# A change to a kernel

A Trainium2 kernel in raw Bass. Each change is traced through the code before it is run; then its result is given, and at the end why.

## The inputs

From the reference program:

~~~python
D_MODEL = 1024
BATCH = 1
SEQ = 256
DEPTH = 2
HEAD_DIM = 64
ROPE_THETA = 10000.0
LN_EPS = 1e-5
A_HEADS = 8
IDX_HEADS = 8
IDX_DIM = 32
DSA_TOPK = 256
DSA_QBLOCK = 128
B_HEADS = 8
B_GROUPS = ((128, 1), (512, 4), (2048, 16))
B_QBLOCK = 128
C_HEADS = 8
MOBA_BLOCK = 256
MOBA_TOPK = 3
MOBA_QCHUNK = 32
N_EXPERTS = 64
N_GROUPS = 8
TOPK_GROUPS = 4
TOP_K = 8
EXPERT_DIM = 256
SHARED_DIM = 256
ROUTED_SCALE = 2.5
ALPHA = (2 * DEPTH) ** 0.25
BETA = (8 * DEPTH) ** -0.25
IN_WIDTHS = (A_HEADS * HEAD_DIM, HEAD_DIM, HEAD_DIM, IDX_HEADS * IDX_DIM, IDX_DIM, IDX_HEADS,
             B_HEADS * HEAD_DIM, B_HEADS * HEAD_DIM, B_HEADS * HEAD_DIM,
             C_HEADS * HEAD_DIM, C_HEADS * HEAD_DIM, C_HEADS * HEAD_DIM,
             D_MODEL, D_MODEL, D_MODEL)
IN_WIDTH = sum(IN_WIDTHS)
kernel_name = 'hybrid_dsa_dilated_moba_moe_block'
F32 = jnp.float32
_drawn_inputs = setup_inputs
def setup_inputs(seed: int = 0) -> dict:
    key = jax.random.key(seed)
    ks = jax.random.split(key, 24)
    D, L = D_MODEL, DEPTH
    nrm = lambda k, shape, s: jax.random.normal(k, shape, F32) * s
    return {
        'x': nrm(ks[0], (BATCH, SEQ, D), 1.0),
        'c': nrm(ks[1], (BATCH, D), 1.0),
        'ada_w': nrm(ks[2], (L, D, 6 * D), 0.1 * D ** -0.5),
        'ada_b': nrm(ks[3], (L, 6 * D), 0.01),
        'w_in': nrm(ks[4], (L, D, IN_WIDTH), D ** -0.5),
        'ik_norm_g': 1.0 + nrm(ks[5], (L, IDX_DIM), 0.02),
        'ik_norm_b': nrm(ks[6], (L, IDX_DIM), 0.02),
        'w_br_a': nrm(ks[7], (L, A_HEADS * HEAD_DIM, D), (A_HEADS * HEAD_DIM) ** -0.5),
        'w_br_b': nrm(ks[8], (L, B_HEADS * HEAD_DIM, D), (B_HEADS * HEAD_DIM) ** -0.5),
        'w_br_c': nrm(ks[9], (L, C_HEADS * HEAD_DIM, D), (C_HEADS * HEAD_DIM) ** -0.5),
        'w_out': nrm(ks[10], (L, D, D), BETA * D ** -0.5),
        'ln1_g': 1.0 + nrm(ks[11], (L, D), 0.02),
        'ln1_b': nrm(ks[12], (L, D), 0.02),
        'w_router': nrm(ks[13], (L, D, N_EXPERTS), D ** -0.5),
        'router_bias': nrm(ks[14], (L, N_EXPERTS), 0.01),
        'w_gate': nrm(ks[15], (L, N_EXPERTS, D, EXPERT_DIM), D ** -0.5),
        'w_up': nrm(ks[16], (L, N_EXPERTS, D, EXPERT_DIM), D ** -0.5),
        'w_down': nrm(ks[17], (L, N_EXPERTS, EXPERT_DIM, D), BETA * EXPERT_DIM ** -0.5),
        'ws_gate': nrm(ks[18], (L, D, SHARED_DIM), D ** -0.5),
        'ws_up': nrm(ks[19], (L, D, SHARED_DIM), D ** -0.5),
        'ws_down': nrm(ks[20], (L, SHARED_DIM, D), BETA * SHARED_DIM ** -0.5),
        'ln2_g': 1.0 + nrm(ks[21], (L, D), 0.02),
        'ln2_b': nrm(ks[22], (L, D), 0.02),
    }
def setup_inputs(seed=0):
    import zlib
    import numpy as np
    out = dict(_drawn_inputs(seed))
    spreads = {}
    factors = {}
    for name, (base, spread) in spreads.items():
        noise = np.random.default_rng([zlib.crc32(name.encode()), seed]).standard_normal(out[name].shape)
        drawn = base * np.exp(spread * noise) if base else spread * noise
        out[name] = __import__('jax').numpy.asarray(drawn.astype(out[name].dtype))
    for name, factor in factors.items():
        out[name] = (out[name] * factor).astype(out[name].dtype)
    return out
~~~

## The kernel

This version passes the check below. Parts that the changes do not touch are left out, as marked.

~~~python
from contextlib import ExitStack
# ... lines 2 to 7 stand in the diff
P = 128
NEG = -1.0e30
SELECTED = -5.0e29
LIMIT = 64
def build(nc, x, cT, ada_w, adaT_b, ada_b, w_in, ik_gb, w_br_a, w_br_b, w_br_c, w_out, ln_gb,
          w_router, router_bias, w_gate, w_up, w_down, ws_gate, ws_up, ws_down,
          ident_c, perm_c, rope_c, ropei_tok_c, mask_c, before_c, slot_c, out):
    L, D, WIN = w_in.shape
    S = x.shape[0]
    E, F = w_gate.shape[1], w_gate.shape[3]
    DH, IH, ID = 64, 8, 32
    KD = D // P
    KF = F // P
    NT = S // P
    SC = 512
# ... lines 23 to 29 left out
    KALL = sum(KEYS)
    A_Q, A_SMALL, B_Q, B_K, B_V, C_Q, C_K, C_V, G_A = 0, 512, 936, 1448, 1960, 2472, 2984, 3496, 4008
# ... lines 32 to 46 stand in the diff
    NP = E // 2
    with ExitStack() as ctx:
        def sb(name, shape, dt=F32):
            return ctx.enter_context(nc.sbuf_tensor(name, shape, dt))
# ... lines 51 to 61 stand in the diff
        ropei_tok = sb("ropei_tok", [P, 2, NT, ID // 2])
        masks = sb("masks", [P, 3, KALL])
# ... lines 64 to 76 stand in the diff
        esum = sb("esum", [P, 4, NT])
        rden = sb("rden", [P, 4, NT])
# ... lines 79 to 90 stand in the diff
        def part(*shape):
# ... lines 92 to 107 left out
        oT = [part(4, S) for _ in range(3)]
# ... lines 109 to 114 left out
        lg = yacc[:].rearrange("p t d -> p (t d)")[:, 0:4 * KALL].rearrange("p (a n) -> p a n", a=4)
        pT = part(2, KALL)
# ... lines 117 to 132 stand in the diff
        ki_done = sb("ki_done", [P, 1])
# ... lines 134 to 143 left out
            (rbias[:].rearrange("p l e -> p (l e)"), router_bias.rearrange("l e -> (l e)").partition_broadcast(P)),
# ... lines 145 to 151 stand in the diff
        wd_free = sem("wd_free")
# ... lines 153 to 156 left out
        acc_ready = sem("acc_ready")
        mod_done = sem("mod_done")
        mod_read = sem("mod_read")
        xT_done = sem("xT_done")
        uT_ready = sem("uT_ready")
# ... lines 162 to 181 left out
        gb_done = sem("gb_done")
        eg_ready = sem("eg_ready")
        merged_done = sem("merged_done")
# ... lines 185 to 187 left out
        norm_done = sem("norm_done")
        router_done = sem("router_done")
# ... lines 190 to 193 left out
        sh_down = sem("sh_down")
# ... lines 195 to 197 left out
        def per_layer(name):
            return [sem(f"{name}{l}") for l in range(L)]
# ... lines 200 to 210 stand in the diff
        pool_chain = sem("pool_chain")
        out_stored = sem("out_stored")
        class Chain:
            def __init__(self, eng, s):
                self.eng, self.s, self.n, self.turn = eng, s, 0, 0
            def __call__(self, ins):
# ... lines 217 to 236 stand in the diff
                    sp.wait_ge(acc_ready, N_ADA * l + j + 1)
                elif kind in rope_at:
# ... lines 239 to 262 stand in the diff
                elif kind in WIN_AT or kind == "gate":
                    c0 = WIN_AT[kind] if kind in WIN_AT else G_A + j * SC
                    w = SMALL if kind == "small" else SC
# ... lines 266 to 274 stand in the diff
                elif kind == "ln":
# ... lines 276 to 287 stand in the diff
                for m, w in enumerate((w_gate, w_up)):
                    sp.dma_start(experts[:, slot, :, m, :],
                                 w[l, bass.ds(e0, 2)].rearrange("e (p k) c -> p e (k c)", k=KD)).then_inc(gu_landed[slot], 16)
                if used is not None:
                    sp.wait_ge(wd_free, used)
# ... lines 293 to 308 stand in the diff
            sp.wait_ge(norm_done, 2 * L)
            sp.dma_start(out.rearrange("(t p) d -> p t d", p=P), xs[:]).then_inc(out_stored, 16)
            sp.wait_ge(out_stored, 16)
        @block.gpsimd
        def _(pool):
# ... lines 314 to 327 left out
        def _(pe):
            mm = nc.tensor.matmul
# ... lines 330 to 336 left out
            def contract(dst, lhs, rhs, n):
# ... lines 338 to 357 stand in the diff
                    pe.wait_ge(rope_done, NROPE * l + r - 1)
                mm(pb[:, 2 + r % 2, 0:S], perm[:, 1 if r in (5, 6) else 0, :], raw[:, r % 2, :], start=True, stop=True)\
                    .then_inc(perm_done, 1)
            def projections(l):
                r = 0
                for name, blocks in (("qa", 4), ("small", 3), ("qb", 4), ("kb", 4), ("vb", 0), ("qc", 4), ("kc", 4), ("vc", 0)):
                    wait_item(pe, l, (name, 0))
                    w = ring_ap(l, (name, 0)).rearrange("p (k c) -> p k c", k=KD)
                    for b in range(blocks):
                        if r >= 2:
                            pe.wait_ge(raw_ready, NROPE * l + r - 1)
                        if name == "small" and b == 0:
                            for h in range(2):
                                ins = contract(pb[64 * h:64 * h + 64, r % 2, 0:S], lambda k: w[:, k, 0:DH],
                                               lambda k: uT[:, k, :], KD)
                        else:
                            c0 = b * P if name != "small" else 2 * DH + (b - 1) * P
                            ins = contract(pb[:, r % 2, 0:S], lambda k: w[:, k, c0:c0 + P], lambda k: uT[:, k, :], KD)
                        ins.then_inc(proj_done, 1)
                        if r:
                            rotate_half(r - 1, l)
                        r += 1
                    if name in ("small", "vb", "vc"):
                        g = ("small", "vb", "vc").index(name)
                        for t in range(NT):
# ... lines 383 to 385 left out
                            if g == 0:
                                contract(pb[:, 4 + t, 0:DH], lhs, lambda k: w[:, k, DH:2 * DH], KD)
                                ins = contract(pb[:, 4 + t, DH:DH + ID + IH], lhs, lambda k: w[:, k, 384:384 + ID + IH], KD)
# ... lines 389 to 397 stand in the diff
                pe.wait_ge(kiT_ready, l + 1)
                pe.wait_ge(rope_done, NROPE * (l + 1))
# ... lines 400 to 409 left out
            ORDER = [(br, h) for br in (1, 2, 0) for h in range(8)]
# ... lines 411 to 437 left out
            def attention(l):
                for i in range(HC + 3):
# ... lines 440 to 443 left out
                    if 3 <= i:
# ... lines 445 to 465 stand in the diff
                    for t in range(NT):
# ... lines 467 to 474 stand in the diff
                ins.then_inc(router_done, 1)
# ... lines 476 to 508 left out
            def compact(l):
                for k in range(KD):
                    for t in range(NT):
# ... lines 512 to 525 stand in the diff
                    pe.wait_ge(xg0_ready[l], n)
                    pe.wait_ge(gu_landed[slot], landed)
# ... lines 528 to 534 left out
                def turn(n, read):
# ... lines 536 to 554 stand in the diff
                    pe.wait_ge(hgT_ready[l], n)
                    pe.wait_ge(wd_landed[slot], landed)
                    for half in range(2):
                        pe.wait_ge((xg0_ready, xg1_ready)[half][l], bank_read)
# ... lines 559 to 584 left out
            for l in range(L):
                pe.wait_ge(consts_landed, 16 * N_CONSTS)
# ... lines 587 to 596 stand in the diff
                branches(l)
                mix_out(l)
                pe.wait_ge(norm_done, 2 * l + 1)
                transpose_x(2 * l + 1)
                router(l)
                wait_item(pe, l, ("sh_gu", 0))
                w = ring_ap(l, ("sh_gu", 0))
# ... lines 604 to 609 stand in the diff
                crowded = pe.value_load(flag[0:1, 0:1], min_val=0, max_val=1)
# ... lines 611 to 615 left out
        def _(act):
            def cp(dst, src):
                return nc.scalar.copy(dst, src)
# ... lines 619 to 622 left out
            def rotary(l, r):
                act.wait_ge(proj_done, NROPE * l + r + 1)
                if r >= 2:
                    act.wait_ge(rope_done, NROPE * l + r - 1)
                cp(raw[:, r % 2, :], pb[:, r % 2, 0:S]).then_inc(raw_ready, 1)
# ... lines 628 to 647 left out
            def heads_out(l, hp):
                act.wait_ge(pv_done, HC * l + 2 * hp + 2)
                br = (1, 2, 0)[hp // 4]
                cp(oT[br][:, hp % 4, :], pb[:, 4 + hp % 2, 0:S]).then_inc(o_read, 1)
            def all_tokens(l):
                with act.Fori(0, E // 4) as i:
                    for e in range(4):
# ... lines 655 to 657 left out
                        nc.scalar.activation(eh[:], pb[:, 0, :], ACT.Exp, scale=-1.0).then_inc(a_exp[l], 1)
                        if e % 2:
# ... lines 660 to 667 stand in the diff
                def step(i, q, last=False):
                    n = i * 2 + (q + 1)
                    act.wait_ge(gu_free, i * 2 + (NP * l + q + 1))
                    nc.scalar.activation(sig, pb[:, 2, 0:F], ACT.Exp, scale=-1.0).then_inc(sig_ready[l], 1)
                    if not last:
# ... lines 673 to 681 stand in the diff
# ... lines 682 to 685 left out
            for l in range(L):
# ... lines 687 to 695 left out
                for t in range(NT):
                    for h in range(IH):
# ... lines 698 to 700 left out
                        nc.scalar.activation(relu[:, i % 2, 0:KEYS[t]], pb[:, 4 + i % 2, 0:KEYS[t]], ACT.Relu,
                                             scale=float(ID) ** -0.5).then_inc(relu_ready, 1)
# ... lines 703 to 710 left out
                for j in range(NGB):
# ... lines 712 to 718 stand in the diff
                act.wait_ge(sh_gu_done, l + 1)
                nc.scalar.activation(eh[:], pb[:, 0, :], ACT.Exp, scale=-1.0).then_inc(sh_exp, 1)
# ... lines 721 to 727 left out
        def _(dve):
# ... lines 729 to 736 left out
            def mod_evacuate(l, j):
                dve.wait_ge(mod_done, N_ADA * l + j + 1)
# ... lines 739 to 776 stand in the diff
            def rotary(l, r):
                q = 2 if r in (5, 6) else 0
                dve.wait_ge(raw_ready, NROPE * l + r + 1)
                if r:
                    dve.wait_ge(rope_done, NROPE * l + r)
                v.tensor_tensor(ropetmp[:, 0, :], raw[:, r % 2, :], rope[:, q, :], ALU.mult)
                dve.wait_ge(perm_done, NROPE * l + r + 1)
                link(v.tensor_tensor(ropetmp[:, 1, :], pb[:, 2 + r % 2, 0:S], rope[:, q + 1, :], ALU.mult))
                v.tensor_tensor(ROPE_DST[r], ropetmp[:, 0, :], ropetmp[:, 1, :], ALU.add).then_inc(rope_done, 1)
# ... lines 786 to 859 left out
            def sigmoid_den(a, link=link):
                link(v.tensor_scalar(a, a, 1.0, None, ALU.add))
                link(v.reciprocal(a, a))
            def merge(l):
# ... lines 864 to 876 stand in the diff
                for t, half in PARTS:
# ... lines 878 to 957 left out
            def all_tokens(l):
# ... lines 959 to 977 left out
                for t, half in PARTS:
                    o = slice(half * 512, half * 512 + 512)
                    ins = v.tensor_tensor(yacc[:, t, o], yacc[:, t, o], g_bc[:, 1, o], ALU.mult)
# ... lines 981 to 989 stand in the diff
# ... lines 990 to 1005 left out
                def step(i, q, turn=0):
# ... lines 1007 to 1010 left out
                    v.tensor_tensor(h_tok, sig, pb[:, 2, F:2 * F], ALU.mult).then_inc(h_tok_ready[l], 1)
                    if turn < NP - 1:
# ... lines 1013 to 1022 stand in the diff
# ... lines 1023 to 1034 left out
                for t, half in PARTS:
                    o = slice(half * 512, half * 512 + 512)
# ... lines 1037 to 1049 stand in the diff
                        logits(l, i)
# ... lines 1051 to 1070 left out
    P, NEG = 128, np.float32(-1.0e30)
    NT = S // P
# ... lines 1073 to 1095 left out
        count = np.zeros(d.shape, np.int64)
# ... lines 1097 to 1103 left out
def kernel(**inputs):
# ... lines 1105 to 1109 left out
    L, D, KD = g["w_in"].shape[0], g["w_in"].shape[1], 8
# ... lines 1111 to 1126 left out
    for name, a in arrays.items():
        a = _np.ascontiguousarray(a)
        given[f"in_{name}"] = a
        args.append(nc.dram_tensor(f"in_{name}", a.shape, _mybir.dt.from_np(a.dtype), kind="ExternalInput").ap())
# ... lines 1131 to 1134 left out
~~~

## The check

Each version is built for the chip and then run in the instruction-level simulator with its race detector on. The run must end, and the outputs must be finite and agree with the reference within bounds. A version can fail by a data race, a semaphore race, a deadlock, NaN or inf, wrong values, a read of memory that it has not written, or a refusal by the build. The simulator fills memory that was never written with NaN and refuses most reads of bytes that still belong to an earlier tile.

## Change 1, to the kernel above

~~~diff
--- before.py
+++ after.py
@@ -2,6 +2,7 @@
 import concourse.bass as bass
 from concourse import mybir
 F32 = mybir.dt.float32
+F32R = mybir.dt.float32r
 ALU = mybir.AluOpType
 ACT = mybir.ActivationFunctionType
 AX = mybir.AxisListType
@@ -32,15 +33,32 @@
     SMALL = B_Q - A_SMALL
     assert WIN == G_A + 3 * D and D == 1024 and NT == 2 and F == 256
     N_ADA = 6 * D // SC
-    RING = 3
-    items = [("ada", j) for j in range(N_ADA)]
-    items += [("qa", 0), ("small", 0), ("qb", 0), ("kb", 0), ("vb", 0), ("qc", 0), ("kc", 0), ("vc", 0)]
-    for br in range(3):
-        items += [("gate", 2 * br), ("br", br), ("gate", 2 * br + 1)]
-    items += [("wout", 0), ("wout", 1), ("ln", 0), ("sh_gu", 0), ("sh_d", 0), ("ln", 1)]
-    NI = len(items)
-    WAVES = {it: n for n, it in enumerate(items)}
-    DMAS_OF = {"sh_gu": 2, "sh_d": 2, "ln": 2}
+    items = [(0, "ada", j) for j in range(4)]
+    for l in range(L):
+        for n, name in enumerate(("qa", "small", "qb", "kb", "vb", "qc", "kc", "vc")):
+            items += [(l, name, 0), (l, "ada", 4 + n)]
+        for n in range(6):
+            items += [(l, "gate", n), (l, "br", n)]
+            if l < L - 1 and n in (1, 2, 3, 4):
+                items.append((l + 1, "ada", n - 1))
+        items += [(l, "wout", 0), (l, "wout", 1), (l, "ln", 0), (l, "sh_gu", 0), (l, "router", 0), (l, "sh_d", 0),
+                  (l, "ln", 1), (l, "scratch", 0)]
+    UNITS, UNIT = 6, KD * F
+    ONE_UNIT = ("br", "ln", "router", "sh_d", "scratch")
+    N_DMAS = {"sh_gu": 2, "ln": 2, "scratch": 0}
+    start, landed, before_in = {}, {}, {}
+    owner, count, pos = [None] * UNITS, [0] * UNITS, 0
+    for it in items:
+        size = 1 if it[1] in ONE_UNIT else 2
+        if pos + size > UNITS:
+            pos = 0
+        start[it] = pos
+        before_in[it] = {owner[u] for u in range(pos, pos + size)} - {None}
+        for u in range(pos, pos + size):
+            owner[u] = it
+        count[pos] += 16 * N_DMAS.get(it[1], 1)
+        landed[it] = count[pos]
+        pos = (pos + size) % UNITS
     WIN_AT = {"qa": A_Q, "small": A_SMALL, "qb": B_Q, "kb": B_K, "vb": B_V, "qc": C_Q, "kc": C_K, "vc": C_V}
     NROPE, NTOK, NIDX, NGB = 23, 6, NT * IH, 3 * KD
     CAP = 64
@@ -51,11 +69,22 @@
         def sem(name):
             return ctx.enter_context(nc.semaphore(name))
         pb = ctx.enter_context(nc.psum_tensor("pb", [P, 8, 512], F32))
-        ring = sb("ring", [P, RING, KD * SC])
+        ring = sb("ring", [P, UNITS * UNIT])
         experts = sb("experts", [P, 2, 2, 3, KD * F])
         xs = sb("xs", [P, NT, D])
-        uT = sb("uT", [P, KD, S])
-        yacc = sb("yacc", [P, NT, D])
+        with ExitStack() as shared:
+            def fp32(name, shape):
+                return shared.enter_context(nc.sbuf_tensor(name, shape, F32))
+            uT = fp32("uT", [P, KD, S])
+            acc = fp32("acc", [P, 2, SC])
+            yacc = fp32("yacc", [P, NT, D])
+            hbuf = fp32("hbuf", [P, 4 * S])
+            eh = fp32("eh", [P, KF * S])
+            sg = fp32("sg", [P, 2, S])
+        u_half = sb("u_half", [P, 2, NT, KD, P], F32R)
+        y_half = sb("y_half", [P, 2, D], F32R)
+        choose = sb("choose", [P, NT, P], F32R)
+        unchoose = sb("unchoose", [P, 2, S], F32R)
         ident = sb("ident", [P, P])
         perm = sb("perm", [P, 2, P])
         rope = sb("rope", [P, 4, S])
@@ -64,13 +93,11 @@
         CAUSAL, DILATED, INDEXED = 0, 1, 2
         ones = sb("ones", [P, P])
         g_bc = sb("g_bc", [P, 2, D])
-        modT = sb("modT", [P, 4, KD])
+        modT = sb("modT", [P, L, 4, KD])
         adaT_bias = sb("adaT_bias", [P, L, 4, KD])
         ikgb = sb("ikgb", [P, L, 2, ID])
         rbias = sb("rbias", [P, L, E])
         silu_c = sb("silu_c", [P, 3, KD])
-        acc = sb("acc", [P, 2, SC])
-        sg = sb("sg", [P, 2, S])
         small = sb("small", [P, 64])
         stats = sb("stats", [P, 4, 6])
         negmax = sb("negmax", [P, 4, NT])
@@ -79,12 +106,12 @@
         gates = sb("gates", [P, NT, E])
         rt = sb("rt", [P, 5, NT, E])
         top8 = sb("top8", [P, NT, 8, 8])
-        hbuf = sb("hbuf", [P, 4 * S])
+        gate_of = sb("gate_of", [P, 1])
         before = sb("before", [P, P])
         slots = sb("slots", [P, CAP])
         place = sb("place", [P, NT, E])
         flag = sb("flag", [P, 1], mybir.dt.int32)
-        eh = sb("eh", [P, KF * S])
+        weigh = sb("weigh", [P, NT, P])
         powc = sb("powc", [P, 2])
         lend = experts[:, 1].rearrange("p e m n -> p (e m n)")
         at = [0]
@@ -117,16 +144,6 @@
         raw = eh[:].rearrange("p (a n) -> p a n", a=2)
         ropetmp = hbuf[:, 512:1024].rearrange("p (a n) -> p a n", a=2)
         hT = hbuf[:, 0:KF * S].rearrange("p (k n) -> p k n", k=KF)
-        u_tok = uT[:].rearrange("p k n -> p (k n)").rearrange("p (t k c) -> p t k c", t=NT, k=KD)
-        yflat = yacc[:].rearrange("p t d -> p (t d)")
-        xg = yflat[:, 0:D].rearrange("p (k s) -> p k s", k=KD)
-        ysb = yflat[:, D:2 * D]
-        h_tok = hbuf[:, 0:F]
-        hgT = hbuf[:, F:2 * F].rearrange("p (k s) -> p k s", k=KF)
-        choose = hbuf[:, 2 * F:3 * F].rearrange("p (t s) -> p t s", t=NT)
-        weigh = hbuf[:, 3 * F:4 * F].rearrange("p (t s) -> p t s", t=NT)
-        weighT = eh[:].rearrange("p (a n) -> p a n", a=2)
-        sig = sg[:, 0, :]
         ki_rows = sb("ki_rows", [P, NT, ID + IH])
         ki_tmp = sb("ki_tmp", [P, NT, ID])
         ki_prod = sb("ki_prod", [P, 4, NT, ID // 2])
@@ -145,7 +162,7 @@
         ]
         N_CONSTS = len(CONST_LOADS)
         consts_landed = sem("consts_landed")
-        ring_landed = [sem(f"ring_landed{i}") for i in range(RING)]
+        ring_landed = [sem(f"ring_landed{u}") for u in range(UNITS)]
         gu_landed = [sem(f"gu_landed{i}") for i in range(2)]
         wd_landed = [sem(f"wd_landed{i}") for i in range(2)]
         gu_free = sem("gu_free")
@@ -200,11 +217,12 @@
         a_gu, a_exp, a_h, a_down, a_yacc, a_chain = (per_layer(n) for n in (
             "all_gu", "all_exp", "all_h", "all_down", "all_yacc", "all_chain"))
         utok_done, utok_ready = per_layer("utok_done"), per_layer("utok_ready")
+        utok_hi = per_layer("utok_hi")
         choose_ready, weigh_ready = per_layer("choose_ready"), per_layer("weigh_ready")
         xg_done, xg0_ready, xg1_ready = per_layer("xg_done"), per_layer("xg0_ready"), per_layer("xg1_ready")
         sig_ready, h_tok_ready = per_layer("sig_ready"), per_layer("h_tok_ready")
-        turned, hgT_ready, weighT_ready = per_layer("turned"), per_layer("hgT_ready"), per_layer("weighT_ready")
-        y0_done, y0_read, y1_read = per_layer("y0_done"), per_layer("y0_read"), per_layer("y1_read")
+        turned, hgT_ready, unchoose_ready = per_layer("turned"), per_layer("hgT_ready"), per_layer("unchoose_ready")
+        y0_done, y_hi, y_ready = per_layer("y0_done"), per_layer("y_hi"), per_layer("y_ready")
         scattered, c_chain = per_layer("scattered"), per_layer("compact_chain")
         yg_ready = sem("yg_ready")
         dve_chain = sem("dve_chain")
@@ -217,20 +235,23 @@
                 ins.then_inc(self.s, 1)
                 self.n += 1
                 self.eng.wait_ge(self.s, self.turn + self.n)
-        def ring_slot(l, item):
-            return (l * NI + WAVES[item]) % RING
         def ring_ap(l, item):
-            return ring[:, ring_slot(l, item)]
-        def dmas_upto(n_global):
-            return sum(DMAS_OF.get(items[n % NI][0], 1) for n in range(n_global % RING, n_global + 1, RING))
+            o = start[(l,) + item] * UNIT
+            return ring[:, o:o + UNIT * (1 if item[0] in ONE_UNIT else 2)]
         def wait_item(eng, l, item):
-            n = l * NI + WAVES[item]
-            eng.wait_ge(ring_landed[n % RING], 16 * dmas_upto(n))
+            eng.wait_ge(ring_landed[start[(l,) + item]], landed[(l,) + item])
+        def scratch(l):
+            a = ring_ap(l, ("scratch", 0))
+            return (a[:, 0:D].rearrange("p (k s) -> p k s", k=KD),
+                    a[:, D:D + F],
+                    a[:, D + F:D + 2 * F],
+                    a[:, D + 2 * F:D + 3 * F].rearrange("p (k s) -> p k s", k=KF),
+                    weigh)
         block = ctx.enter_context(nc.Block())
         @block.sync
         def _(sp):
-            def used(n):
-                l, (kind, j) = n // NI, items[n % NI]
+            def used(item):
+                l, kind, j = item
                 rope_at = {"qa": 4, "qb": 11, "kb": 15, "qc": 19, "kc": 23}
                 tok_at = {"small": 2, "vb": 4, "vc": 6}
                 if kind == "ada":
@@ -239,24 +260,27 @@
                     sp.wait_ge(proj_done, NROPE * l + rope_at[kind])
                 elif kind in tok_at:
                     sp.wait_ge(tok_done, NTOK * l + tok_at[kind])
-                elif kind == "gate":
+                elif kind in ("gate", "br"):
                     sp.wait_ge(gb_done, NGB * l + 4 * (j + 1))
-                elif kind == "br":
-                    sp.wait_ge(gb_done, NGB * l + KD * (j + 1))
                 elif kind == "wout":
                     sp.wait_ge(y_done, 4 * l + 2 * (j + 1))
                 elif kind == "ln":
                     sp.wait_ge(norm_done, 2 * l + j + 1)
                 elif kind == "sh_gu":
                     sp.wait_ge(sh_gu_done, l + 1)
+                elif kind == "router":
+                    sp.wait_ge(router_done, l + 1)
+                elif kind == "sh_d":
+                    sp.wait_ge(sh_down, l + 1)
                 else:
-                    sp.wait_ge(sh_down, l + 1)
-            def load_item(l, m):
-                n = l * NI + m
-                kind, j = items[m]
-                if n >= RING:
-                    used(n - RING)
-                dst, s = ring[:, n % RING], ring_landed[n % RING]
+                    sp.wait_ge(norm_done, 2 * l + 2)
+            def load_item(item):
+                l, kind, j = item
+                if kind == "scratch":
+                    return
+                for it in sorted(before_in[item], key=items.index):
+                    used(it)
+                dst, s = ring_ap(l, (kind, j)), ring_landed[start[item]]
                 if kind == "ada":
                     sp.dma_start(dst.rearrange("p (k c) -> p k c", k=KD),
                                  ada_w[l, :, j * SC:(j + 1) * SC].rearrange("(p k) c -> p k c", k=KD)).then_inc(s, 16)
@@ -266,9 +290,9 @@
                     sp.dma_start(dst.rearrange("p (k c) -> p k c", k=KD)[:, :, 0:w],
                                  w_in[l, :, c0:c0 + w].rearrange("(p k) c -> p k c", k=KD)).then_inc(s, 16)
                 elif kind == "br":
-                    w = (w_br_a, w_br_b, w_br_c)[j]
+                    w, c0 = (w_br_a, w_br_b, w_br_c)[j // 2], (j % 2) * SC
                     sp.dma_start(dst.rearrange("p (b c) -> p b c", b=4),
-                                 w[l].rearrange("(b p) c -> p b c", p=P)).then_inc(s, 16)
+                                 w[l, :, c0:c0 + SC].rearrange("(b p) c -> p b c", p=P)).then_inc(s, 16)
                 elif kind == "wout":
                     sp.dma_start(dst.rearrange("p (k c) -> p k c", k=KD),
                                  w_out[l, :, j * SC:(j + 1) * SC].rearrange("(k p) c -> p k c", p=P)).then_inc(s, 16)
@@ -276,12 +300,12 @@
                     for m in range(2):
                         sp.dma_start(dst[:, m * D:(m + 1) * D], ln_gb[l, j, m].partition_broadcast(P)).then_inc(s, 16)
                 elif kind == "sh_gu":
-                    sp.dma_start(dst[:, 0:KD * F], ws_gate[l].rearrange("(p k) c -> p (k c)", k=KD)).then_inc(s, 16)
-                    sp.dma_start(dst[:, KD * F:2 * KD * F], ws_up[l].rearrange("(p k) c -> p (k c)", k=KD)).then_inc(s, 16)
+                    for m, w in enumerate((ws_gate, ws_up)):
+                        sp.dma_start(dst[:, m * UNIT:(m + 1) * UNIT], w[l].rearrange("(p k) c -> p (k c)", k=KD)).then_inc(s, 16)
+                elif kind == "sh_d":
+                    sp.dma_start(dst, ws_down[l].rearrange("(p k) c -> p (k c)", k=KF)).then_inc(s, 16)
                 else:
-                    sp.dma_start(dst[:, 0:KF * D], ws_down[l].rearrange("(p k) c -> p (k c)", k=KF)).then_inc(s, 16)
-                    sp.dma_start(dst[:, KF * D:KF * D + KD * E],
-                                 w_router[l].rearrange("(p k) c -> p (k c)", k=KD)).then_inc(s, 16)
+                    sp.dma_start(dst[:, 0:KD * E], w_router[l].rearrange("(p k) c -> p (k c)", k=KD)).then_inc(s, 16)
             def load_pair(l, slot, e0, used=None):
                 if used is not None:
                     sp.wait_ge(gu_free, used)
@@ -293,16 +317,21 @@
                 sp.dma_start(experts[:, slot, :, 2, :],
                              w_down[l, bass.ds(e0, 2)].rearrange("e (p k) c -> p e (k c)", k=KF)).then_inc(wd_landed[slot], 16)
             EARLY = 2
+            at = 0
             for l in range(L):
-                for m in range(EARLY if l else 0, NI):
-                    load_item(l, m)
-                    if items[m] == ("vc", 0):
+                end = items.index((l, "scratch", 0))
+                while at < end:
+                    load_item(items[at])
+                    if items[at] == (l, "ada", 10):
                         load_pair(l, 0, 0, NP * l if l else None)
+                    at += 1
+                at += 1
                 sp.wait_ge(y_done, 4 * (l + 1))
                 load_pair(l, 1, 2)
                 if l < L - 1:
-                    for m in range(EARLY):
-                        load_item(l + 1, m)
+                    for _ in range(EARLY):
+                        load_item(items[at])
+                        at += 1
                 with sp.Fori(1, NP // 2) as i:
                     for slot in range(2):
                         load_pair(l, slot, i * 4 + 2 * slot, i * 2 + (NP * l + slot - 1))
@@ -338,20 +367,20 @@
                 for k in range(n):
                     ins = mm(dst, lhs(k), rhs(k), start=(k == 0), stop=(k == n - 1))
                 return ins
-            def modulation(l):
-                for j in range(N_ADA):
-                    pe.wait_ge(acc_ready, N_ADA * l + j + 1)
-                    if j >= 2:
-                        pe.wait_ge(mod_read, N_ADA * l + j - 1)
-                    if j // 2 in (2, 5):
-                        ins = mm(pb[:, 5 + j % 2, :], ones[:], acc[:, j % 2, :], start=True, stop=True)
-                    else:
-                        q = (0, 1, None, 2, 3)[j // 2]
-                        h = 64 * (j % 2)
-                        for k in range(KD):
-                            ins = mm(pb[h:h + 64, 7, q * KD + k:q * KD + k + 1], acc[:, j % 2, k::KD], ones[:, 0:1],
-                                     start=True, stop=True)
-                    ins.then_inc(mod_done, 1)
+            def modulation(l, j):
+                a = N_ADA * l + j
+                pe.wait_ge(acc_ready, a + 1)
+                if a >= 2:
+                    pe.wait_ge(mod_read, a if j in (5, 11) else a - 1)
+                if j // 2 in (2, 5):
+                    ins = mm(pb[:, 6, :], ones[:], acc[:, j % 2, :], start=True, stop=True)
+                else:
+                    q = (0, 1, None, 2, 3)[j // 2]
+                    h = 64 * (j % 2)
+                    for k in range(KD):
+                        ins = mm(pb[h:h + 64, 7, q * KD + k:q * KD + k + 1], acc[:, j % 2, k::KD], ones[:, 0:1],
+                                 start=True, stop=True)
+                ins.then_inc(mod_done, 1)
             def rotate_half(r, l):
                 pe.wait_ge(raw_ready, NROPE * l + r + 1)
                 if r >= 2:
@@ -389,9 +418,12 @@
                             else:
                                 ins = contract(pb[:, 4 + t, :], lhs, lambda k: w[:, k, :], KD)
                             ins.then_inc(tok_done, 1)
+                    for j in {"small": (4,), "qb": (5,), "kb": (6,), "vb": (7,), "qc": (8,), "kc": (9,), "vc": (10, 11)}.get(name, ()):
+                        modulation(l, j)
                 rotate_half(r - 1, l)
             def indexer(l):
                 pe.wait_ge(ki_ready, l + 1)
+                pe.wait_ge(mod_read, N_ADA * (l + 1))
                 for t in range(NT):
                     ins = nc.tensor.transpose(pb[:, 6, t * P:(t + 1) * P], ki_tok[:, t * P:(t + 1) * P], ident[:])
                 ins.then_inc(kiT_done, 1)
@@ -445,21 +477,23 @@
                         values(l, i - 3)
             def branches(l):
                 pe.wait_ge(o_read, HC // 2 * (l + 1))
-                for br in range(3):
-                    wait_item(pe, l, ("br", br))
-                    wb = ring_ap(l, ("br", br)).rearrange("p (b c) -> p b c", b=4)
-                    for k in range(KD):
-                        j = br * KD + k
-                        if k % 4 == 0:
-                            wait_item(pe, l, ("gate", 2 * br + k // 4))
-                        wg = ring_ap(l, ("gate", 2 * br + k // 4)).rearrange("p (k c) -> p k c", k=KD)
-                        if j >= 2:
-                            pe.wait_ge(merged_done, NGB * l + j - 1)
-                        contract(pb[:, 2 + j % 2, 0:S], lambda b: wb[:, b, k * P:(k + 1) * P], lambda b: oT[br][:, b, :], 4)
-                        contract(pb[:, j % 2, 0:S], lambda q: wg[:, q, (k % 4) * P:(k % 4 + 1) * P],
-                                 lambda q: uT[:, q, :], KD).then_inc(gb_done, 1)
+                for j in range(NGB):
+                    br, k, n = j // KD, j % KD, j // 4
+                    if j % 4 == 0:
+                        wait_item(pe, l, ("gate", n))
+                        wait_item(pe, l, ("br", n))
+                        wg = ring_ap(l, ("gate", n)).rearrange("p (k c) -> p k c", k=KD)
+                        wb = ring_ap(l, ("br", n)).rearrange("p (b c) -> p b c", b=4)
+                    if j >= 2:
+                        pe.wait_ge(merged_done, NGB * l + j - 1)
+                    c = slice((k % 4) * P, (k % 4 + 1) * P)
+                    contract(pb[:, 2 + j % 2, 0:S], lambda b: wb[:, b, c], lambda b: oT[br][:, b, :], 4)
+                    contract(pb[:, j % 2, 0:S], lambda q: wg[:, q, c], lambda q: uT[:, q, :], KD).then_inc(gb_done, 1)
+                    if l < L - 1 and j in (9, 14, 19, 23):
+                        modulation(l + 1, (9, 14, 19, 23).index(j))
             def mix_out(l):
                 pe.wait_ge(merged_done, NGB * (l + 1))
+                pe.wait_ge(mod_read, min(N_ADA * (l + 1) + 4, N_ADA * L))
                 for half in range(2):
                     wait_item(pe, l, ("wout", half))
                     w = ring_ap(l, ("wout", half)).rearrange("p (k c) -> p k c", k=KD)
@@ -467,8 +501,8 @@
                         contract(pb[:, 4 + 2 * half + t, :], lambda k: mergedT[:, k, t * P:(t + 1) * P],
                                  lambda k: w[:, k, :], KD).then_inc(y_done, 1)
             def router(l):
-                wait_item(pe, l, ("sh_d", 0))
-                w = ring_ap(l, ("sh_d", 0))[:, KF * D:KF * D + KD * E].rearrange("p (k c) -> p k c", k=KD)
+                wait_item(pe, l, ("router", 0))
+                w = ring_ap(l, ("router", 0))[:, 0:KD * E].rearrange("p (k c) -> p k c", k=KD)
                 pe.wait_ge(uT_ready, 2 * KD * (l + 1))
                 for t in range(NT):
                     ins = contract(pb[:, 2, t * E:(t + 1) * E], lambda k: uT[:, k, t * P:(t + 1) * P], lambda k: w[:, k, :], KD)
@@ -512,14 +546,15 @@
                         o = (k % 4) * P
                         ins = nc.tensor.transpose(pb[:, 2 * t + k // 4, o:o + P], uT[:, k, t * P:(t + 1) * P], ident[:])
                 ins.then_inc(utok_done[l], 1)
-                pe.wait_ge(utok_ready[l], 2)
+                pe.wait_ge(utok_ready[l], NT)
+                xg, _, h_tok, hgT, weigh = scratch(l)
                 def gather(n, read):
                     pe.wait_ge(choose_ready[l], n)
                     for k in range(KD):
                         if read is not None and k % 4 == 0:
-                            pe.wait_ge((y0_read, y1_read)[k // 4][l], read)
-                        ins = contract(pb[:, k // 4, (k % 4) * P:(k % 4 + 1) * P], lambda t: u_tok[:, t, k, :],
-                                       lambda t: choose[:, t, :], NT)
+                            pe.wait_ge(y_ready[l], read * 2 - 1 + k // 4)
+                        ins = contract(pb[:, k // 4, (k % 4) * P:(k % 4 + 1) * P], lambda n: u_half[:, n % 2, n // 2, k, :],
+                                       lambda n: choose[:, n // 2, :], 2 * NT)
                         if k % 4 == 3:
                             ins.then_inc(xg_done[l], 1)
                 def up(n, slot, landed):
@@ -536,19 +571,21 @@
                     pe.wait_ge(h_tok_ready[l], n)
                     pe.wait_ge(weigh_ready[l], n)
                     if read is not None:
-                        pe.wait_ge(weighT_ready[l], read)
+                        pe.wait_ge(unchoose_ready[l], read)
                     for k in range(KF):
                         nc.tensor.transpose(pb[:, 3, k * P:(k + 1) * P], h_tok[:, k::KF], ident[:])
                     for t in range(NT):
                         ins = nc.tensor.transpose(pb[:, 3, S + t * P:S + (t + 1) * P], weigh[:, t, :], ident[:])
                     ins.then_inc(turned[l], 1)
                 def scatter(n, parity, last=False):
-                    pe.wait_ge(weighT_ready[l], n)
+                    pe.wait_ge(unchoose_ready[l], n)
                     for half in range(2):
-                        pe.wait_ge((y0_read, y1_read)[half][l], n)
+                        pe.wait_ge(y_ready[l], n * 2 - 1 + half)
                         for t in range(NT):
-                            ins = mm(pb[:, 4 + 2 * half + t, :], weighT[:, parity, t * P:(t + 1) * P],
-                                     ysb[:, half * 512:(half + 1) * 512], start=False, stop=True, skip_group_check=True)
+                            for part in range(2):
+                                ins = mm(pb[:, 4 + 2 * half + t, :], unchoose[:, parity, t * P:(t + 1) * P],
+                                         y_half[:, part, half * 512:(half + 1) * 512], start=False, stop=True,
+                                         skip_group_check=True)
                     if last:
                         ins.then_inc(scattered[l], 1)
                 def down_pair(n, slot, landed, bank_read):
@@ -587,10 +624,11 @@
                 pe.wait_ge(ones_ready, 1)
                 if l:
                     pe.wait_ge(norm_done, 2 * l)
-                modulation(l)
+                if l == 0:
+                    for j in range(4):
+                        modulation(0, j)
                 transpose_x(2 * l)
                 pe.wait_ge(uT_ready, KD * (2 * l + 1))
-                pe.wait_ge(mod_read, N_ADA * (l + 1))
                 projections(l)
                 indexer(l)
                 attention(l)
@@ -604,6 +642,7 @@
                 gate_up(w[:, 0:KD * F].rearrange("p (k c) -> p k c", k=KD),
                         w[:, KD * F:2 * KD * F].rearrange("p (k c) -> p k c", k=KD), sh_gu_done)
                 pe.wait_ge(sh_h, l + 1)
+                wait_item(pe, l, ("sh_d", 0))
                 down(ring_ap(l, ("sh_d", 0))[:, 0:KF * D].rearrange("p (k c) -> p k c", k=KF), sh_down)
                 places(l)
                 pe.wait_ge(flag_ready, l + 1)
@@ -660,8 +699,11 @@
                             act.wait_ge(a_down[l], i * 4 + (e + 1))
                             act.sem_inc(wd_free, 1)
             def compact(l):
+                xg, sig, _, hgT, _ = scratch(l)
                 act.wait_ge(utok_done[l], 1)
-                cp(u_tok[:, 0].rearrange("p k c -> p (k c)"), pb[:, 0:2, :].rearrange("p b n -> p (b n)")).then_inc(utok_ready[l], 1)
+                for t in range(NT):
+                    cp(u_half[:, 0, t].rearrange("p k c -> p (k c)"), pb[:, 2 * t:2 * t + 2, :].rearrange("p b n -> p (b n)"))\
+                        .then_inc(utok_hi[l], 1)
                 def gathered(n):
                     act.wait_ge(xg_done[l], n * 2 - 1)
                     cp(xg[:, 0:4, :].rearrange("p k s -> p (k s)"), pb[:, 0, :]).then_inc(xg0_ready[l], 1)
@@ -673,9 +715,12 @@
                         gathered(n + 1)
                     act.wait_ge(turned[l], n)
                     cp(hgT.rearrange("p k s -> p (k s)"), pb[:, 3, 0:F]).then_inc(hgT_ready[l], 1)
-                    cp(weighT[:, q % 2, :], pb[:, 3, F:2 * F]).then_inc(weighT_ready[l], 1)
-                    act.wait_ge(y0_done[l], n)
-                    cp(ysb[:, 0:512], pb[:, 0, :]).then_inc(y0_read[l], 1)
+                    for half in range(2):
+                        act.wait_ge(*((wd_free, i * 2 + (NP * l + q + 1)) if half else (y0_done[l], n)))
+                        if not half:
+                            act.wait_ge(unchoose_ready[l], n)
+                        nc.scalar.mul(y_half[:, 0, half * 512:(half + 1) * 512], pb[:, half, :], gate_of[:, 0:1])\
+                            .then_inc(y_hi[l], 1)
                 gathered(1)
                 step(0, 0)
                 with act.Fori(0, (NP - 4) // 2) as i:
@@ -712,7 +757,7 @@
                     act.wait_ge(gb_done, NGB * l + j + 1)
                     if j >= 2:
                         act.wait_ge(merged_done, NGB * l + j - 1)
-                    nc.scalar.activation(sg[:, j % 2, :], pb[:, j % 2, 0:S], ACT.Exp, scale=-1.0).then_inc(eg_ready, 1)
+                    nc.scalar.activation(sg[:, j % 2, :], pb[:, j % 2, 0:S], ACT.Sigmoid).then_inc(eg_ready, 1)
                 act.wait_ge(router_done, l + 1)
                 nc.scalar.activation(rt[:, 0, :, :], pb[:, 2, 0:NT * E].rearrange("p (t e) -> p t e", t=NT), ACT.Exp,
                                      scale=-1.0).then_inc(er_ready, 1)
@@ -739,38 +784,33 @@
                 piece, half = j // 2, j % 2
                 if piece in (2, 5):
                     q = (piece - 2) // 3
-                    if piece == 2 and half == 0:
+                    if j == 4:
                         dve.wait_ge(gbias_landed, 32 * (l + 1))
                     a = g_bc[:, q, half * SC:(half + 1) * SC]
-                    v.scalar_tensor_tensor(a, pb[:, 5 + half, :], 1.0, a, ALU.add, ALU.add).then_inc(mod_read, 1)
+                    v.scalar_tensor_tensor(a, pb[:, 6, :], 1.0, a, ALU.add, ALU.add).then_inc(mod_read, 1)
                 else:
                     q = (0, 1, None, 2, 3)[piece]
                     h = slice(64 * half, 64 * half + 64)
-                    v.scalar_tensor_tensor(modT[h, q, :], pb[h, 7, q * KD:(q + 1) * KD], float(q % 2),
+                    v.scalar_tensor_tensor(modT[h, l, q, :], pb[h, 7, q * KD:(q + 1) * KD], float(q % 2),
                                            adaT_bias[h, l, q, :], ALU.add, ALU.add).then_inc(mod_read, 1)
-            def modulation(l):
-                for j in range(N_ADA):
-                    wait_item(dve, l, ("ada", j))
-                    w = ring_ap(l, ("ada", j)).rearrange("p (k c) -> p k c", k=KD)
-                    if j >= 2:
-                        dve.wait_ge(mod_done, N_ADA * l + j - 1)
-                    a = acc[:, j % 2, :]
-                    link(v.tensor_scalar(a, w[:, 0, :], silu_c[:, 1, 0:1], None, ALU.mult))
-                    for k in range(1, KD):
-                        ins = v.scalar_tensor_tensor(a, w[:, k, :], silu_c[:, 1, k:k + 1], a, ALU.mult, ALU.add)
-                        if k < KD - 1:
-                            link(ins)
-                    ins.then_inc(acc_ready, 1)
-                    if j:
-                        mod_evacuate(l, j - 1)
-                mod_evacuate(l, N_ADA - 1)
-                dve.wait_ge(mod_read, N_ADA * (l + 1))
+            def modulation(l, j):
+                wait_item(dve, l, ("ada", j))
+                w = ring_ap(l, ("ada", j)).rearrange("p (k c) -> p k c", k=KD)
+                if N_ADA * l + j >= 2:
+                    dve.wait_ge(mod_done, N_ADA * l + j - 1)
+                a = acc[:, j % 2, :]
+                link(v.tensor_scalar(a, w[:, 0, :], silu_c[:, 1, 0:1], None, ALU.mult))
+                for k in range(1, KD):
+                    ins = v.scalar_tensor_tensor(a, w[:, k, :], silu_c[:, 1, k:k + 1], a, ALU.mult, ALU.add)
+                    if k < KD - 1:
+                        link(ins)
+                ins.then_inc(acc_ready, 1)
             def modulate(n):
                 for k in range(KD):
                     dve.wait_ge(xT_done, KD // 2 * n + k // 2 + 1)
                     q = 2 * (n % 2)
-                    v.tensor_scalar(uT[:, k, :], pb[:, k // 2, (k % 2) * S:(k % 2 + 1) * S], modT[:, q + 1, k:k + 1],
-                                    modT[:, q, k:k + 1], ALU.mult, ALU.add).then_inc(uT_ready, 1)
+                    v.tensor_scalar(uT[:, k, :], pb[:, k // 2, (k % 2) * S:(k % 2 + 1) * S], modT[:, n // 2, q + 1, k:k + 1],
+                                    modT[:, n // 2, q, k:k + 1], ALU.mult, ALU.add).then_inc(uT_ready, 1)
             ROPE_DST = [qT[0][:, b, :] for b in range(4)] + [kT[0][:, 0, :]] + [qiT[:, b, :] for b in range(2)]
             for br in (1, 2):
                 ROPE_DST += [qT[br][:, b, :] for b in range(4)] + [kT[br][:, b, :] for b in range(4)]
@@ -864,13 +904,19 @@
                 for j in range(NGB):
                     dve.wait_ge(eg_ready, NGB * l + j + 1)
                     a = sg[:, j % 2, :]
-                    sigmoid_den(a)
                     m = mergedT[:, j % KD, :]
                     if j < KD:
                         v.tensor_tensor(m, a, pb[:, 2 + j % 2, 0:S], ALU.mult).then_inc(merged_done, 1)
                     else:
                         link(v.tensor_tensor(a, a, pb[:, 2 + j % 2, 0:S], ALU.mult))
                         v.tensor_tensor(m, m, a, ALU.add).then_inc(merged_done, 1)
+                    if l < L - 1 and j in (7, 12, 17, 22):
+                        n = (7, 12, 17, 22).index(j)
+                        modulation(l + 1, n)
+                        if n:
+                            mod_evacuate(l + 1, n - 1)
+                if l < L - 1:
+                    mod_evacuate(l + 1, 3)
                 dve.wait_ge(merged_done, NGB * (l + 1))
             PARTS = [(t, half) for half in range(2) for t in range(NT)]
             def norm(n, weighted=False):
@@ -981,9 +1027,12 @@
                 ins.then_inc(yg_ready, 1)
             def compact(l):
                 link = Chain(dve, c_chain[l])
-                dve.wait_ge(utok_done[l], 1)
-                v.tensor_copy(u_tok[:, 1].rearrange("p k c -> p (k c)"), pb[:, 2:4, :].rearrange("p b n -> p (b n)"))\
-                    .then_inc(utok_ready[l], 1)
+                xg, sig, h_tok, _, weigh = scratch(l)
+                for t in range(NT):
+                    dve.wait_ge(utok_hi[l], t + 1)
+                    v.tensor_tensor(u_half[:, 1, t].rearrange("p k c -> p (k c)"),
+                                    pb[:, 2 * t:2 * t + 2, :].rearrange("p b n -> p (b n)"),
+                                    u_half[:, 0, t].bitcast(F32).rearrange("p k c -> p (k c)"), ALU.subtract).then_inc(utok_ready[l], 1)
                 def choice(e0, gathered):
                     if gathered is not None:
                         dve.wait_ge(xg_done[l], gathered)
@@ -1013,10 +1062,16 @@
                         gathered(n + 1)
                     if turn < NP - 2:
                         choice(e0 + 4, None)
+                    dve.wait_ge(hgT_ready[l], n)
+                    v.tensor_reduce(gate_of[:], pb[:, 3, F:2 * F], AX.X, ALU.add)
+                    v.tensor_scalar(unchoose[:, q % 2, :], pb[:, 3, F:2 * F], 0.0, None, ALU.is_gt).then_inc(unchoose_ready[l], 1)
                     if turn < NP - 1:
                         weights(e0 + 2, n)
-                    dve.wait_ge(wd_free, i * 2 + (NP * l + q + 1))
-                    v.tensor_copy(ysb[:, 512:1024], pb[:, 1, :]).then_inc(y1_read[l], 1)
+                    for half in range(2):
+                        dve.wait_ge(y_hi[l], i * 4 + (2 * q + half + 1))
+                        o = slice(half * 512, (half + 1) * 512)
+                        v.scalar_tensor_tensor(y_half[:, 1, o], pb[:, half, :], gate_of[:, 0:1], y_half[:, 0, o].bitcast(F32),
+                                               ALU.mult, ALU.subtract).then_inc(y_ready[l], 1)
                 choice(0, None)
                 weights(0, None)
                 gathered(1)
@@ -1037,13 +1092,25 @@
                     ins = v.tensor_tensor(yacc[:, t, o], pb[:, 4 + 2 * half + t, :], g_bc[:, 1, o], ALU.mult)
                 ins.then_inc(yg_ready, 1)
             for l in range(L):
-                modulation(l)
+                if l == 0:
+                    for j in range(4):
+                        modulation(0, j)
+                        if j:
+                            mod_evacuate(0, j - 1)
+                    mod_evacuate(0, 3)
+                    dve.wait_ge(mod_read, 4)
                 modulate(2 * l)
-                for r in range(7):
-                    rotary(l, r)
-                indexer_keys(l)
-                for r in range(7, NROPE):
-                    rotary(l, r)
+                r = 0
+                for n, (blocks, evacuated) in enumerate(((4, ()), (3, (4,)), (4, (5,)), (4, (6,)), (0, (7,)), (4, (8,)), (4, (9,)),
+                                                         (0, (10, 11)))):
+                    for _ in range(blocks):
+                        rotary(l, r)
+                        r += 1
+                    modulation(l, 4 + n)
+                    if n == 1:
+                        indexer_keys(l)
+                    for j in evacuated:
+                        mod_evacuate(l, j)
                 indexer(l)
                 for i in range(HC + 1):
                     if i < HC:
~~~

### Trace

1. The diff, hunk by hunk.
 - `F32R` is added. The item list becomes (layer, kind, index) tuples with `ada` interleaved; the ring becomes 6 units of 2048 floats, and `start`, `landed` and `before_in` are computed.
 - SBUF: `ring` is resized. `uT`, `acc`, `yacc`, `hbuf`, `eh` and `sg` sit in an inner stack that closes. `u_half`, `y_half`, `choose` and `unchoose` are new F32R tensors. `modT` gains a layer axis, `gate_of` and `weigh` are new, and old views are dropped.
 - Semaphores: `ring_landed` now has 6; `utok_hi`, `unchoose_ready`, `y_hi` and `y_ready` are new.
 - SP: `used` takes an item, `load_item` waits on every owner in `before_in`, and the issue loop walks `at`.
 - PE: modulation goes one piece at a time, with bank 6 for the broadcast pieces; branches are interleaved with the next layer's modulation; gather and scatter run in hi/lo parts.
 - ACT: Sigmoid for gates, high parts scaled by `gate_of`. DVE: low parts, `unchoose`, interleaved modulation.

2. Ring size. The old ring was 3 × 4096 floats = 48 KiB and the new one is 6 × 2048 floats = 48 KiB. Items in `ONE_UNIT` hold at most 2048 floats: `br` 4 × 512, `ln` 2 × 1024, `sh_d` 2 × 1024, `router` 8 × 64. `scratch` uses 1024 + 3 × 256 = 1792. All fit.

3. Ring positions, by hand. ada0..3 take units 0-1, 2-3, 4-5, 0-1, leaving pos 2. The sixteen two-unit items qa..ada11 advance 32 units, so pos = 34 mod 6 = 4. Then for layer 0:
 - gate0 4-5, br0 0, gate1 1-2, br1 3, (1,ada,0) 4-5;
 - gate2 0-1, br2 2, (1,ada,1) 3-4, pos 5;
 - gate3 needs two units, 5 + 2 > 6, so pos 0: 0-1; br3 2, (1,ada,2) 3-4;
 - gate4 0-1, br4 2, (1,ada,3) 3-4; gate5 0-1, br5 2;
 - wout0 3-4, pos 5; wout1 0-1; ln0 2; sh_gu 3-4; router 5, pos 0; sh_d 0; ln1 1; scratch 2, pos 3;
 - layer 1: qa 3-4, pos 5; (1,ada,4) wraps, since 5 + 2 > 6, to units 0-1.

4. Does scratch clash with its former owner? Unit 2 last held ln0. PE waits `pe.wait_ge(norm_done, 2 * l + 1)` before `transpose_x(2 * l + 1)`, and the compaction work follows that. DVE itself performs the norm that read ln0. The skipped load for scratch therefore leaves nothing unordered here, and `landed` for it is not awaited by any printed line.

5. Who owned the ring units of the early loads? `EARLY = 2` is unchanged. For l = 0 the `while at < end` loop stops at (0,scratch,0), `at += 1` passes it, then SP runs `sp.wait_ge(y_done, 4 * (l + 1))`, `load_pair(l, 1, 2)`, and `load_item(items[at])` twice. These are (1,qa,0) and (1,ada,4).
 - (1,qa,0), units 3-4: `before_in` is {(0,sh_gu,0)}, so the wait is `sh_gu_done` >= 1. The shared expert supplies this without more routed weights.
 - (1,ada,4), units 0-1: `before_in` is {(0,sh_d,0), (0,ln,1)}. `for it in sorted(before_in[item], key=items.index): used(it)` waits `sh_down` >= 1, then, for `ln` with j = 1, `sp.wait_ge(norm_done, 2 * l + j + 1)` = `norm_done` >= 2.

6. Can `norm_done` reach 2 while SP is parked there? Layer 0's first norm gives 1, as PE's `pe.wait_ge(norm_done, 2 * l + 1)` reads it. The value 2 comes from layer 0's second norm; PE's layer-1 start waits `pe.wait_ge(norm_done, 2 * l)` = 2, and the store waits `2 * L`. The second norm consumes the routed result that `compact` or `all_tokens` produces.

 Those need E // 2 = 32 pairs. At this point SP has issued only pair 0 (after (0,ada,10)) and the pair at expert 2. The rest come from `with sp.Fori(1, NP // 2) as i:`, which stands after the early loads on the same SP stream. PE's `up` waits `pe.wait_ge(gu_landed[slot], landed)` for each pair, so the third pair never lands.

 Cycle: SP waits for norm 2, norm 2 waits for the experts, and the experts wait for SP's next `load_pair`.

7. Could the old code have had the same wait? It used n - RING with RING = 3: n = NI asked for sh_gu, n = NI + 1 asked for sh_d. Neither was ln1. The new layout makes ada4 cover ln1's unit, so the wait is new. The `all_tokens` path does not help: the SP wait precedes the Fori whichever path is taken.

8. Recheck of the one doubtful count: if ada4 were at 5 plus a wrapped unit it would avoid ln1, but `if pos + size > UNITS: pos = 0` forbids that, and router's `(5 + 1) % 6` puts sh_d at 0 and ln1 at 1. The position stands.

9. The inner stack's sizes. Freed: 8192 + 4096 + 8192 + 4096 + 2048 + 2048 = 28672 bytes. The new F32R tensors: 16384 + 8192 + 1024 + 2048 = 27648 bytes. If the freed space is reused from its start, `ident` (512 bytes) and the first half of `perm` lie over `sg[:, 1, :]`, bytes 27648 to 28672. ACT writes that half at j = 1 in the branches, after the constants landed. The later `ident` reads are ordered behind it by `eg_ready` and `merged_done`, so this would not be a race, and the output would never be reached. The allocator's placement is not printed, so this ranks second.

10. Bank 6 in modulation. `pe.wait_ge(mod_read, a if j in (5, 11) else a - 1)` makes j = 5 wait for evacuation of j = 4 before bank 6 is rewritten; for j = 4 bank 6 has no earlier broadcast piece pending. `indexer` waits `mod_read >= N_ADA * (l + 1)` before using bank 6, which closes that reuse.

11. Early modulation order: for layer 0 ada0..3, DVE fills `acc` under `mod_done` >= j - 1, and PE computes pieces 0..3 before `transpose_x`. The first trips advance; nothing earlier stops the kernel in the printed lines.

12. Weighing. The circular wait of steps 5 and 6 is certain on every schedule, because it is fixed by the static ring positions and SP's program order. It is met in layer 0, before any output is stored. The possible overlap on `ident` and `perm` would be neither a race nor a hang. The forecast is a hang with SP on `norm_done` >= 2 and PE on `gu_landed` for the third pair.

Verdict before the run: it deadlocks (chance of passing: 4 in 100).

### Result

The version deadlocked.

~~~text
DeadlockException: Deadlock detected!
simulate(): machine quiescent with 9 timeline(s) still parked — deadlock:
  Core 0: PE waits for DVE, DVE waits for PE.
  The program has branches, so an instruction said to be still to come may never run.
  Core 0: PE is stuck at I-643 (EventSemaphore, just before kernel.py:381): acc_ready (Sem117) is 7 and must be >= 8. DVE I-5636 (TensorScalarPtr, kernel.py:804) would add 1, but comes 10 instructions after I-5617, where DVE is stuck; 16 more instructions would add to it.
  Core 0: DVE is stuck at I-5617 (TensorTensor, kernel.py:824): perm_done (Sem124) is 14 and must be >= 15. PE I-664 (Matmult, kernel.py:388) would add 1, but comes 19 instructions after I-643, where PE is stuck; 31 more instructions would add to it.
  Core 0: ACT is stuck at I-4362 (EventSemaphore, just before kernel.py:657): proj_done (Sem122) is 15 and must be >= 16. PE I-661 (Matmult, kernel.py:368) would add 1, but comes 17 instructions after I-643, where PE is stuck; 30 more instructions would add to it.
  Core 0: PL is stuck at I-319 (TensorTensor, kernel.py:347): var_ready (Sem146) is 1 and must be >= 2. DVE I-6318 (TensorScalarPtr, kernel.py:935) would add 1, but comes 410 instructions after I-5617, where DVE is stuck; 4 more instructions would add to it.
  Core 0: SP is stuck at I-78 (DMACopy, kernel.py:290): acc_ready (Sem117) 
~~~

## Trying a fix

PE is parked at `acc_ready` >= 8 (value 7), modulation j = 7 after `vb`. DVE is parked at `perm_done` >= 15 (value 14), `rotary` r = 14, ahead of the eighth accumulation. PE delays `rotate_half(14)` until `qc` block 15, behind that modulation. ACT's `proj_done` 16 follows; SP's line is cut. The added modulation loop set this off. After `vc`, j = 10 likewise precedes `rotate_half(22)`. Both rotations must be issued after the tokens and before modulation; postponing modulation instead would block DVE's evacuation of j = 7. Step 5's wait on `norm_done` is also real, so only (1,qa,0) may be early. Step 9's space recounts: 28672 - 27648 = 1024, exactly `weigh`; allocated next, it covers `sg[:, 1, :]` instead of `ident`, likely under stack reuse.

~~~diff
--- before.py
+++ after.py
@@ -86,4 +86,5 @@
         choose = sb("choose", [P, NT, P], F32R)
         unchoose = sb("unchoose", [P, 2, S], F32R)
+        weigh = sb("weigh", [P, NT, P])
         ident = sb("ident", [P, P])
         perm = sb("perm", [P, 2, P])
@@ -112,5 +113,4 @@
         place = sb("place", [P, NT, E])
         flag = sb("flag", [P, 1], mybir.dt.int32)
-        weigh = sb("weigh", [P, NT, P])
         powc = sb("powc", [P, 2])
         lend = experts[:, 1].rearrange("p e m n -> p (e m n)")
@@ -317,5 +317,5 @@
                 sp.dma_start(experts[:, slot, :, 2, :],
                              w_down[l, bass.ds(e0, 2)].rearrange("e (p k) c -> p e (k c)", k=KF)).then_inc(wd_landed[slot], 16)
-            EARLY = 2
+            EARLY = 1
             at = 0
             for l in range(L):
@@ -404,5 +404,5 @@
                             ins = contract(pb[:, r % 2, 0:S], lambda k: w[:, k, c0:c0 + P], lambda k: uT[:, k, :], KD)
                         ins.then_inc(proj_done, 1)
-                        if r:
+                        if r and (name, b) != ("qc", 0):
                             rotate_half(r - 1, l)
                         r += 1
@@ -419,7 +419,8 @@
                                 ins = contract(pb[:, 4 + t, :], lhs, lambda k: w[:, k, :], KD)
                             ins.then_inc(tok_done, 1)
+                    if name in ("vb", "vc"):
+                        rotate_half(r - 1, l)
                     for j in {"small": (4,), "qb": (5,), "kb": (6,), "vb": (7,), "qc": (8,), "kc": (9,), "vc": (10, 11)}.get(name, ()):
                         modulation(l, j)
-                rotate_half(r - 1, l)
             def indexer(l):
                 pe.wait_ge(ki_ready, l + 1)
~~~

Rotations 14 and 22 now precede the modulation that waits for DVE, and each rotation is still issued once, so `perm_done` stays 23 per layer. The early load waits only for `sh_gu_done`. Moving `weigh` makes the second group 28672 bytes without raising the total. The risk is a further fault in the new split and scratch code, or an ordering in the left-out lines over the shared bytes; a pass is more likely than not. Chance of passing: 73 in 100.

The patched version passed the check.

The run ends with correct values, so the deadlock is cured (not run on a chip). No hunk ran alone: the runs do not show that `EARLY = 1` or the `weigh` move was needed. The first rests on the recount of the ring in the printed code, the latter on a guessed allocator. Loading `(1, ada, 4)` before the expert loop is given up. "Both rotations must be issued after the tokens" is too strong: ahead of the modulation suffices. "Postponing modulation instead would block DVE's evacuation of j = 7" holds if piece 7 is put off past all of `qc`. Put just after `rotate_half(14)` in `qc` block 0, it would block too: PE gets there only with `qc`'s weights, and SP loads those only at `acc_ready` >= 8, which DVE gives only after `rotary` r = 14.

## Why change 1 failed

The rule: where two engines each wait for the other's next signal, the waits must not close a cycle: the signal that one engine waits for may stand behind a wait of the other only if that wait can be met without work that the first engine has still to issue. Before the change PE and DVE finished all twelve pieces before `projections`, so a rotation issued one block late never stood behind a modulation that waits for DVE.

The second rule, for SP: a load issued ahead of the expert loop may wait only for signals that need no later pair. `norm_done` 2 of layer 0 needs them all. The old ring's two early loads waited only for the shared expert.

A chip would hang too: the Trainium skill's page "Debugging Trainium Hangs" names unsatisfiable semaphore waits as a cause.

The trace in hindsight. The outcome was reached by a wrong cause. Steps 5 and 6 decided it: SP parked on `norm_done` 2.

- Step 11, "nothing earlier stops the kernel in the printed lines", is false: it looked only at pieces 0 to 3, and piece 7 stops PE in layer 0's projections.
- Step 12, "a hang with SP on `norm_done` >= 2 and PE on `gu_landed`", is false: both are parked on `acc_ready`.

Recounted, steps 3 to 6 hold: `(1, ada, 4)` falls on units 0-1, last held by sh_d and ln1, so that second deadlock is real but later, and the failing run never reached it. The patched version avoids it with `EARLY = 1`, which leaves that load until after the expert loop. Step 9's sum of 28672 against 27648 bytes is right. Its overlap depends on unprinted allocator placement, and the runs leave it open, since no version ran with the two rotations mended and `weigh` unmoved.

To carry over. When work that waits on another engine is interleaved into a software-pipelined loop, list both engines' order at every insertion point, and look first at passes with zero blocks, where the step issued one block late has not been issued yet.
